# A change to a kernel

A Trainium2 kernel in raw Bass. Each change is traced through the code before it is run; then its result is given, and at the end why.

## The inputs

From the reference program:

~~~python
D_MODEL = 1024
BATCH = 1
SEQ = 256
DEPTH = 1
HEAD_DIM = 64
MOBA_HEADS = 8
NSA_HEADS = 8
NSA_KV_HEADS = 2
NSA_GROUP = NSA_HEADS // NSA_KV_HEADS
MIX_WIDTH = (MOBA_HEADS + NSA_HEADS) * HEAD_DIM
MOBA_BLOCK = 256
MOBA_TOPK = 3
NSA_CMP_LEN = 32
NSA_CMP_STRIDE = 16
NSA_SLC_BLOCK = 64
NSA_SLC_TOPN = 16
NSA_WINDOW = 512
NSA_BRANCHES = 3
N_EXPERTS = 32
TOP_K = 4
D_FF = D_MODEL
SWIGLU_LIMIT = 7.0
SWIGLU_ALPHA = 1.702
MOE_ROW_BLOCK = 256
Q_BLOCK = 64
RMS_EPS = 1e-5
NEG_BIG = -1e30
NSA_GATE_COLS = NSA_BRANCHES * NSA_HEADS
IN_COLS = 3 * MOBA_HEADS * HEAD_DIM + NSA_HEADS * HEAD_DIM + 2 * NSA_BRANCHES * NSA_KV_HEADS * HEAD_DIM + NSA_GATE_COLS
kernel_name = 'hybrid_moba_nsa_moe_alibi'
_drawn_inputs = setup_inputs
def setup_inputs(seed: int = 0) -> dict:
    key = jax.random.key(seed)
    k = jax.random.split(key, 20)
    hd, L = HEAD_DIM, NSA_CMP_LEN
    def nrm(kk, shape, scale):
        return jax.random.normal(kk, shape, jnp.float32) * scale
    return {
        'x': nrm(k[0], (BATCH, SEQ, D_MODEL), 1.0),
        'attn_norm_g': 1.0 + nrm(k[1], (DEPTH, D_MODEL), 0.02),
        'w_in': nrm(k[2], (DEPTH, D_MODEL, IN_COLS), D_MODEL ** -0.5),
        'cmp_pe_k': nrm(k[3], (DEPTH, L, hd), 0.1),
        'cmp_pe_v': nrm(k[4], (DEPTH, L, hd), 0.1),
        'cmp_w1_k': nrm(k[5], (DEPTH, L * hd, hd), (L * hd) ** -0.5),
        'cmp_w2_k': nrm(k[6], (DEPTH, hd, hd), hd ** -0.5),
        'cmp_w1_v': nrm(k[7], (DEPTH, L * hd, hd), (L * hd) ** -0.5),
        'cmp_w2_v': nrm(k[8], (DEPTH, hd, hd), hd ** -0.5),
        'w_out': nrm(k[9], (DEPTH, MIX_WIDTH, D_MODEL), MIX_WIDTH ** -0.5),
        'ffn_norm_g': 1.0 + nrm(k[10], (DEPTH, D_MODEL), 0.02),
        'w_router': nrm(k[11], (DEPTH, D_MODEL, N_EXPERTS), D_MODEL ** -0.5),
        'b_router': nrm(k[12], (DEPTH, N_EXPERTS), 0.01),
        'w_up': nrm(k[13], (DEPTH, N_EXPERTS, D_MODEL, 2 * D_FF), D_MODEL ** -0.5),
        'b_up': nrm(k[14], (DEPTH, N_EXPERTS, 2 * D_FF), 0.01),
        'w_down': nrm(k[15], (DEPTH, N_EXPERTS, D_FF, D_MODEL), D_FF ** -0.5),
        'b_down': nrm(k[16], (DEPTH, N_EXPERTS, D_MODEL), 0.01),
        'final_norm_g': 1.0 + nrm(k[17], (D_MODEL,), 0.02),
    }
def setup_inputs(seed=0):
    import zlib
    import numpy as np
    out = dict(_drawn_inputs(seed))
    spreads = {}
    factors = {'cmp_pe_k': 3.153, 'b_up': 8.0, 'b_down': 8.0, 'final_norm_g': 2.872}
    for name, (base, spread) in spreads.items():
        noise = np.random.default_rng([zlib.crc32(name.encode()), seed]).standard_normal(out[name].shape)
        drawn = base * np.exp(spread * noise) if base else spread * noise
        out[name] = __import__('jax').numpy.asarray(drawn.astype(out[name].dtype))
    for name, factor in factors.items():
        out[name] = (out[name] * factor).astype(out[name].dtype)
    return out
~~~

## The kernel

This version passes the check below. Parts that the changes do not touch are left out, as marked.

~~~python
from contextlib import ExitStack
import concourse.bass as bass
from concourse import mybir
P = 128
ALU = mybir.AluOpType
ACT = mybir.ActivationFunctionType
AX = mybir.AxisListType
F32 = mybir.dt.float32
I32 = mybir.dt.int32
U32 = mybir.dt.uint32
ds = bass.ds
TOK = 64
# ... lines 13 to 17 left out
def hybrid_layer(nc, x, attn_norm_g, w_in, cmp_pe_k, cmp_pe_v, cmp_w1_k, cmp_w2_k, cmp_w1_v, cmp_w2_v, w_out,
                 ffn_norm_g, w_router, b_router, w_up, b_up, w_down, b_down, final_norm_g, out):
    _, S, D = x.shape
    E = w_router.shape[2]
    F = w_down.shape[2]
    HD = 64
    H = 8
    G = 2
    HG = H // G
    NT = S // P
    KD = D // P
# ... lines 29 to 40 left out
    UNITS = 10
    PAIRS = UNITS // 2
# ... lines 43 to 49 left out
    UP_UNITS = 4
    DOWN_UNITS = 2
    EXPERT_UNITS = UP_UNITS + DOWN_UNITS
    HALVED = 2
    HALF_END = UNITS + EXPERT_UNITS * HALVED
    EXTRAS = (UNITS, 2 * UNITS + 1, 3 * UNITS + 2)
    slots = [("slc", 0), ("slc", 1), ("win", 0), ("win", 1), ("slc", 2), ("slc", 3), ("win", 2), ("win", 3),
             ("moba", 0), ("moba", 1), ("moba", 2), ("moba", 3)]
    NSLOT = len(slots)
# ... lines 59 to 65 stand in the diff
    ctx = ExitStack()
    with ctx:
        def sb(name, shape, dt=F32):
            return ctx.enter_context(nc.sbuf_tensor(name, shape, dt))
        def sem(name):
            return ctx.enter_context(nc.semaphore(name))
        ps = ctx.enter_context(nc.psum_tensor("ps", [P, 8, 512], F32))
        def spot(u):
# ... lines 74 to 80 stand in the diff
        mv = ring[:, spot(7), 3072:4096].rearrange("p (n d) -> p n d", n=2)
        xT = ring[:, spot(8), 0:2048].rearrange("p (k q) -> p k q", k=KD)
        tabs = ring[:, spot(8), 2048:4096].rearrange("p (h q) -> p h q", h=8)
        gfin = extra[:, 2048:3072]
        xs = extra[:, 0:2048].rearrange("p (n d) -> p n d", n=NT)
        xnT = extra[:, 0:2048].rearrange("p (k q) -> p k q", k=KD)
# ... lines 87 to 92 left out
        ident = sb("ident", [P, P])
        upper = sb("upper", [P, P])
        ones = sb("ones", [P, P])
        prm = ring[0:48, spot(7), 3072:3072 + P]
        gf_rows = ring[0:2, spot(7), 3200:3712]
        gf_rowsT = sb("gf_rowsT", [P, 4, 2])
# ... lines 99 to 103 left out
        w1k = ring[:, spot(9), 0:1024].rearrange("p (c j) -> p c j", j=HD)
        w1v = ring[:, spot(9), 1024:2048].rearrange("p (c j) -> p c j", j=HD)
        WORK = 5656
        work = sb("work", [P, WORK])
        at = [0]
# ... lines 109 to 136 left out
        at[0] = BUP_AT
        R = [carve(2 * LP * 15, 2, LP, 15) for _ in range(2)]
        hx = carve(64)
        assert at[0] <= BUP_AT + 1024
# ... lines 141 to 147 left out
        cz_r = cz.rearrange("p n (a g r c) -> p (n a) r g c", a=2, g=G, r=2)
        attention_end = at[0]
        at[0] = 0
# ... lines 151 to 154 left out
        x2T = extra[:, 2048:4096].rearrange("p (k q) -> p k q", k=KD)
        aside = work[:, 0:2048]
        av = t3
        iota_t = carve(128)
        lg = carve(72, 2, 36)
        lgx = carve(72, 2, 36)
# ... lines 161 to 166 stand in the diff
        trec = carve(2)
        M = carve(64, 2, 32)
        posp = carve(66, 2, 33)
        Wt = carve(66, 2, 33)
        assert at[0] == BUP_AT
# ... lines 172 to 174 left out
        eye2 = carve(32)
        pcol = carve(2)
        pm = carve(128, 2, 64)
        xg = carve(512)
        aT = yv.rearrange("p (a b) -> p a b", a=4)
        xgT = carve(512, 8, 64)
        dump = [xg, xgT.rearrange("p a b -> p (a b)")]
        cnt = carve(1)
        ecol = carve(1)
        more_k = carve(MORE)
        flag = carve(MORE)
# ... lines 186 to 197 stand in the diff
        cT = carve(256, 2, 128)
        br = cT[:, 0, 0:E]
        prmT = cT[:, 1, 0:48]
        gaT = prmT[:, 0:KD]
        gfT = prmT[:, KD:2 * KD]
# ... lines 203 to 205 left out
        TB = [4, 5]
        OB = [6, 7]
        XB = SB + OB
        XG, XTB = 0, 1
        UP = ps[:, 2:4, :]
        LOGITS = [7, 2]
        PLACES = [3, 5]
        OUT = [[4, 5], [6, 7]]
        x_in = [sem(f"x_in{n}") for n in range(NT)]
        win_in = {c: [sem(f"{c}_in{u}") for u in range(4 if c == "nq" else 2)] for c in CHUNKS}
        wout_in = [sem(f"wout_in{n}") for n in range(2)]
        once_in = [sem(f"once_in{u}") for u in range(UNITS + 1)]
        place_in = [sem(f"place_in{u}") for u in range(UNITS)]
# ... lines 219 to 228 left out
        eye2_ready = sem("eye2_ready")
# ... lines 230 to 251 left out
        job_done = sem("job_done")
# ... lines 253 to 272 left out
        cexp_done = sem("cexp_done")
        cp_ready = sem("cp_ready")
        half_done = sem("half_done")
# ... lines 276 to 282 stand in the diff
        x2T_ready = sem("x2T_ready")
        m_ready = sem("m_ready")
        pm0_ready = sem("pm0_ready")
# ... lines 286 to 295 left out
        xg_done = sem("xg_done")
        xg_read = sem("xg_read")
        xgT_done = sem("xgT_done")
        xgT_read = sem("xgT_read")
        bias_used = sem("bias_used")
        up_used = sem("up_used")
# ... lines 302 to 336 left out
        def out_of(slot, m):
# ... lines 338 to 340 left out
            return ps[m * HD:(m + 1) * HD, OB[i // 2], (i % 2) * S:(i % 2) * S + S]
        def job_free(eng, name):
            j = job_at[name]
            if j >= 2:
                eng.wait_ge(bank_read[j % 2], j // 2)
        def wait_job_read(eng, *names):
            for n in names:
                eng.wait_ge(bank_read[job_at[n] % 2], job_at[n] // 2 + 1)
        def job_bank(name):
            return ps[:, PJ[job_at[name] % 2], :]
        def slot_of(g):
            return spot(g - sum(x < g for x in EXTRAS))
        def single(g):
            return extra[:, :] if g in EXTRAS else ring[:, slot_of(g), :]
# ... lines 355 to 359 left out
        def loaded_by(g):
            return once_in[UNITS] if g in EXTRAS else place_in[slot_of(g)]
        def arrivals(last):
            return sum(2 if UNITS <= g < HALF_END else 1 for g in same_place(last)
# ... lines 364 to 370 stand in the diff
        def pair_loaded(m, c, i):
            return m * 48 + 16 * ((3 * (LOOPED - PAIRED) + 3 * c + i) // PAIRS + 1)
        def pair_place(i):
            return ring[:, 2 * i:2 * i + 2, :].rearrange("p a n -> p (a n)")
        block = ctx.enter_context(nc.Block())
        @block.sync
        def _(sp):
            for n in range(NT):
                sp.dma_start(xt[:, n, :], x_v[n]).then_inc(x_in[n], 16)
            def load_win(c, half, lo, n, at):
                k = slice(4 * half, 4 * half + 4)
                place = ring[:, spot(CHUNKS.index(c)), 0:KD * chunk_width[c]].rearrange("p (k n) -> p k n", k=KD)
                sp.dma_start(place[:, k, at:at + n], win_v[:, k, lo:lo + n]).then_inc(win_in[c][half], 16)
            nq = ring[:, spot(CHUNKS.index("nq")), :].rearrange("p (k n) -> p k n", k=KD)
# ... lines 385 to 397 left out
            for c, lo in (("mq", 0), ("mk", 512), ("mv", 1024)):
                for half in range(2):
                    load_win(c, half, lo, 512, 0)
            def load_unit(e, u, place, loaded):
                part = slice(u % 2 * UNIT, u % 2 * UNIT + UNIT)
                if u < UP_UNITS:
                    sp.dma_start(place, up_v[ds(e, 1), u // 2].rearrange("a p f -> p (a f)")[:, part])\
                      .then_inc(loaded, 16)
                else:
                    sp.dma_start(place, down_v[ds(e, 1)].rearrange("a p f -> p (a f)")[:, part])\
                      .then_inc(loaded, 16)
            def half_of(place, half):
                return place[:, half * UNIT // 2:(half + 1) * UNIT // 2]
            def load_half(e, u, half, at, loaded):
                part = slice(u % 2 * UNIT + half * UNIT // 2, u % 2 * UNIT + (half + 1) * UNIT // 2)
                rows = up_v[ds(e, 1), u // 2] if u < UP_UNITS else down_v[ds(e, 1)]
                sp.dma_start(at, rows.rearrange("a p f -> p (a f)")[:, part]).then_inc(loaded, 16)
            def load_pair(e, i, place, loaded):
                if i < 2:
                    sp.dma_start(place, up_v[ds(e, 1), i].rearrange("a p f -> p (a f)")).then_inc(loaded, 16)
                else:
                    sp.dma_start(place, down_v[ds(e, 1)].rearrange("a p f -> p (a f)")).then_inc(loaded, 16)
# ... lines 420 to 429 stand in the diff
                    sp.wait_ge(job_done, job_at["cm1"] + 1)
                    for h in range(2):
                        sp.dma_start(wout_moba[:, h], w_out[0, 0:512, h * 512:(h + 1) * 512]
                                     .rearrange("(i p) n -> p i n", p=P)).then_inc(wout_in[1], 16)
                sp.wait_ge(job_done, job_at[last_job_of_chunk[c]] + 1)
                if u == 0:
                    load_half(0, 0, 0, half_of(single(0), 0), once_in[0])
                    load_half(1, 5, 1, half_of(single(UNITS + 1), 1), place_in[spot(0)])
                else:
                    load_unit(0, u, single(u), once_in[u])
# ... lines 440 to 450 stand in the diff
            load_half(0, 0, 1, aside, once_in[0])
            sp.wait_ge(half_done, 3)
            load_half(1, 3, 0, half_of(single(9), 0), once_in[9])
            sp.wait_ge(half_done, 5)
            load_half(1, 3, 1, half_of(single(9), 1), once_in[9])
            load_half(1, 4, 0, half_of(extra, 0), once_in[UNITS])
            sp.wait_ge(logits_done, 2)
            load_half(1, 4, 1, half_of(extra, 1), once_in[UNITS])
            sp.wait_ge(first_half_used, 1)
            load_half(1, 5, 0, half_of(single(UNITS + 1), 0), place_in[spot(0)])
            sp.wait_ge(first_half_used, 2)
            load_half(2, 0, 0, half_of(single(UNITS + 2), 0), place_in[spot(1)])
            used(1)
            load_half(2, 0, 1, half_of(single(UNITS + 2), 1), place_in[spot(1)])
            def half_used(g):
                b, u = g // EXPERT_UNITS, g % EXPERT_UNITS
                if u < UP_UNITS:
                    sp.wait_ge(first_half_used, b * UP_UNITS + u + 1)
                else:
                    sp.wait_ge(first_down_used, b * DOWN_UNITS + u - UP_UNITS + 1)
            for g in range(UNITS + 3, HALF_END):
                half_used(user_of_place(g))
                load_half(g // EXPERT_UNITS, g % EXPERT_UNITS, 0, half_of(single(g), 0), loaded_by(g))
# ... lines 474 to 478 left out
            def load_pairs(b, c):
                for i in range(3):
                    if i == 0:
                        sp.wait_ge(up_used, b * UP_UNITS + (4 - 2 * UP_UNITS))
                    elif i == 1:
                        sp.wait_ge(down_used, b * DOWN_UNITS + (2 - 2 * DOWN_UNITS))
                    else:
                        sp.wait_ge(up_used, b * UP_UNITS + (2 - UP_UNITS))
# ... lines 487 to 523 left out
        def _(pool):
# ... lines 525 to 553 left out
            for h in range(H):
                pool.tensor_scalar(ctab[:, :, 4 * (h % HG // 2) + 2 * (h // HG) + h % 2, :], cdist, nsa_slope[h], None,
                                   ALU.mult).then_inc(ctab_ready, 1)
# ... lines 557 to 581 left out
        def _(act):
# ... lines 583 to 604 left out
            def read_job(name):
                j = job_at[name]
                act.wait_ge(job_done, j + 1)
# ... lines 608 to 648 left out
            def read_pT(s, m):
# ... lines 650 to 652 left out
                act.activation(pT[:, m, :], ps[:, TB[m], 0:3 * P], ACT.Copy).then_inc(pT_read, 1)
            for s in range(NSLOT + 1):
# ... lines 655 to 663 left out
                if s == NSLOT - 1:
                    act.wait_ge(pv_done, NSLOT - 2)
                    act.activation(oT[:, 4:6, :], ps[:, OB[0], :].rearrange("p (k q) -> p k q", k=2), ACT.Copy)\
                       .then_inc(moba01_read, 1)
                for name in jobs_of_slot.get(s, []):
                    if name in by_act:
                        read_job(name)
                    if name == "cm2":
                        for a in range(2):
                            act.dma_start(bup[a * E:a * E + E, :], b_up[0, :, a * F:(a + 1) * F]).then_inc(bup_in, 16)
# ... lines 674 to 679 left out
                        act.wait_ge(cz_ready, 1)
                        act.activation(cz_h[:, :, :, 0:NC], cz_h[:, :, :, 0:NC], ACT.Exp, scale=-1.0)\
                           .then_inc(cexp_done, 1)
# ... lines 683 to 692 stand in the diff
                    act.wait_ge(squared[0], 3 + part)
                act.activation(dump[part][:, 0:hi - lo], xt[:, n, lo:hi], ACT.Square, accum_out=sq_sum[:, j, part:part + 1])\
                   .then_inc(squared[0], 1)
            def read_x2T(n, k0, k1, bank, turned):
                act.wait_ge(xT_ps, turned)
                act.activation(x2T[:, k0:k1, n * P:(n + 1) * P],
                               ps[:, bank, 0:(k1 - k0) * P].rearrange("p (k q) -> p k q", q=P), ACT.Copy)\
                   .then_inc(x2T_ready, 1)
# ... lines 701 to 708 left out
            square_part(3, 0, 1, 0, 512)
            read_x2T(1, 0, 4, PJ[0], 7)
            act.wait_ge(part_added, 4)
# ... lines 712 to 717 stand in the diff
            def read_xg(b):
                act.wait_ge(xg_done, b + 1)
                act.activation(xg.rearrange("q (j p) -> q j p", j=4),
                               ps[:, XG, :].rearrange("q (p j) -> q j p", j=4), ACT.Copy)\
                   .then_inc(xg_read, 1)
# ... lines 723 to 725 left out
            def read_rest(b, prev):
                act.wait_ge(cT_done, b + 1)
                if prev:
                    act.wait_ge(comb_done, b)
                act.activation(cT, ps[:, XG, 0:256].rearrange("p (n q) -> p n q", n=2), ACT.Copy).then_inc(cT_read, 1)
                act.wait_ge(aT_done, b + 1)
                act.activation(aT[:, 0:2, :], UP[:, 0, 0:256].rearrange("p (a q) -> p a q", a=2), ACT.Copy,
                               scale=1.0 / ALPHA)\
                   .then_inc(aT_read, 1)
                act.wait_ge(down_used, b * DOWN_UNITS + DOWN_UNITS)
                act.activation(yv, ps[:, XG, :], ACT.Copy).then_inc(y_read, 1)
            def select(b, e):
# ... lines 738 to 744 stand in the diff
            read_xg(1)
            read_rest(0, False)
            def run(i):
                select(i + 1, i + 1)
                silu(i)
                read_xg(i + 1)
# ... lines 751 to 754 left out
            act.activation(WT, ps[2 * E:3 * E, XTB, 128:384], ACT.Copy).then_inc(wT_read, 1)
# ... lines 756 to 761 left out
            act.activation(root[:, 5:6], ident[:, 0:1], ACT.Sqrt)
# ... lines 763 to 789 left out
            for half in range(2):
                h = slice(512 * half, 512 * half + 512)
                act.wait_ge(scaled_by_g, half + 1)
                act.activation(xs[:, 0, h], xs[:, 0, h], ACT.Copy, scale=rstd[:, 4:5]).then_inc(fin_act, 1)
        @block.tensor
        def _(pe):
# ... lines 796 to 806 left out
            pe.transpose(ps[:, TB[0], 0:8], prm[0:8, :], ident[0:8, 0:8]).then_inc(prmT_ps, 1)
# ... lines 808 to 833 left out
            def job(name):
# ... lines 835 to 885 left out
                elif name == "cm2":
                    pe.wait_ge(gelu_done, 2)
                    for g in range(G):
                        pe.matmul(b[g * HD:(g + 1) * HD, 0:NC], w2k, hTk[0:HD, g * NC:(g + 1) * NC],
                                  start=True, stop=True)
                    for g in range(G):
                        t = pe.matmul(b[:, 64 + g * HD:64 + (g + 1) * HD],
                                      hTv[HD:2 * HD, g].rearrange("p a n -> p (a n)"), w2v, start=True, stop=True)
                elif kind == "cs":
# ... lines 895 to 899 left out
                elif kind == "ct":
                    pe.wait_ge(cp_ready, 1)
                    for a in range(2):
                        for n in range(NT):
                            t = pe.transpose(b[:, a * S + n * P:a * S + (n + 1) * P],
                                             cz[:, n, a * P:(a + 1) * P], ident[:, :])
                elif kind == "om":
                    n, half = int(name[2]), int(name[3])
                    pe.wait_ge(nsa_read, 2)
                    t = project(b, n, half * 512, half * 512 + 512, 0)
# ... lines 910 to 921 stand in the diff
                kind, i = slots[s]
                if kind == "moba":
                    wait_job_read(pe, "mq%d" % (i // 2), "mk%d" % (i if i >= 2 else 0))
# ... lines 925 to 934 left out
            def turn(s):
                for m in range(2):
# ... lines 937 to 939 left out
                    for k in range(3):
                        t = pe.transpose(ps[:, TB[m], k * P:(k + 1) * P],
                                         z[:, (s % 2) * 2 + m, k * P:(k + 1) * P], ident[:, :])
                    t.then_inc(pT_done, 1)
            def values(s):
# ... lines 945 to 948 left out
                first = slots[s] in (("slc", 0), ("slc", 2), ("moba", 0), ("moba", 2), ("moba", 3))
                for m in range(2):
                    pe.matmul(out_of(s, m), head_of(s, m)[2](0), pT[:, m, 0:S], start=first, stop=True,
                              skip_group_check=True)
                for m in range(2):
                    t = pe.matmul(out_of(s, m)[:, P:S], head_of(s, m)[2](1), pT[:, m, S:S + P], start=False, stop=True,
                                  skip_group_check=True)
                t.then_inc(pv_done, 1)
            def compressed_values():
                wait_job_read(pe, "ct")
                for j in range(HG):
                    t = pe.matmul(ps[:, OB[j // 2], (j % 2) * S:(j % 2) * S + S], vc[:, j % 2, :], pcT[:, j // 2, :],
                                  start=False, stop=True, skip_group_check=True)
# ... lines 962 to 975 left out
            def turn_x2(n, ks, bank, added, read):
                pe.wait_ge(part_added, added)
# ... lines 978 to 989 stand in the diff
            def gather_tile(n):
                for h in range(2):
                    t = pe.matmul(ps[h * 64:(h + 1) * 64, XG, :], pm[:, n, :], xt[:, n, h * 512:(h + 1) * 512],
                                  start=(n == 0), stop=(n == 1), skip_group_check=True)
                return t
            def gather(b, first=False):
                pe.wait_ge(pm_ready, b + 1)
                if not first:
# ... lines 998 to 1000 left out
                t.then_inc(xg_done, 1)
            def gather_turn(b):
                pe.wait_ge(xg_read, b + 1)
                for j in range(4):
                    t = pe.transpose(ps[:, XTB, j * P:(j + 1) * P], xg[:, j * P:(j + 1) * P], ident[:, :])
                t.then_inc(xgT_done, 1)
            def up_bias(b, prev):
                pe.wait_ge(sel_ready, b + 1)
                if prev:
                    pe.wait_ge(aT_read, b * 2)
                for a in range(2):
                    for h in range(2):
                        t = pe.matmul(UP[h * 64:h * 64 + 64, a, :], sel[a * E:a * E + E],
# ... lines 1014 to 1033 stand in the diff
                                              row[:, a * 64:(a + 1) * 64, h, :],
                                              start=False, stop=(k == KD - 1), skip_group_check=True)
                            if last and k == KD - 1 and a == 0:
                                t.then_inc(half_up, 1)
                        if halves and j == 0:
                            t.then_inc(first_half_used, 1)
                    t.then_inc(up_used, 1)
            def combine_turn(b, ahead):
                pe.wait_ge(pw_ready, b + 1)
                pe.wait_ge(xg_read, b + 1 + ahead)
                for n in range(NT):
                    t = pe.transpose(ps[:, XG, n * P:(n + 1) * P], pw[:, n, :], ident[:, :])
                t.then_inc(cT_done, 1)
            def act_turn(b):
                pe.wait_ge(a_ready, b + 1)
                for j in range(4):
                    t = pe.transpose(UP[:, j // 2, (j % 2) * P:(j % 2 + 1) * P], av[:, j, :],
                                     ident[:, :])
                t.then_inc(aT_done, 1)
            def down(b, unit, last=False, halves=False):
                pe.wait_ge(aT_read, b * 2 + 2)
                pe.wait_ge(cT_read, b + 1)
                for u in range(DOWN_UNITS):
                    w = unit(UP_UNITS + u)
                    for j in range(4):
                        if last and (u, j) == (1, 2):
                            pe.wait_ge(last_half_in[UP_UNITS + u], 16)
                        for h in range(2):
                            t = pe.matmul(ps[h * 64:(h + 1) * 64, XG, :],
# ... lines 1063 to 1065 left out
                                          skip_group_check=True)
# ... lines 1067 to 1078 left out
            def in_pairs(m, c):
                def unit(u):
                    i = pair_at(c, u // 2)
                    pe.wait_ge(pair_in[i], pair_loaded(m, c, u // 2))
                    return ring[:, 2 * i + u % 2, :]
                return unit
            def in_singles(b):
                def unit(u):
                    pe.wait_ge(*single_in(EXPERT_UNITS * b + u))
                    return single(EXPERT_UNITS * b + u)
                return unit
# ... lines 1090 to 1100 left out
            def tables(b):
                pe.wait_ge(xgT_read, b + 1)
# ... lines 1103 to 1122 left out
            def down_bias():
                pe.wait_ge(late_in, 16)
                for n in range(NT):
                    for h in range(2):
                        pe.matmul(ps[:, OUT[n][h], :], WT[:, n * P:(n + 1) * P], bd[:, h * 512:(h + 1) * 512],
                                  start=False, stop=True, skip_group_check=True)
            def residual():
                for n in range(NT):
                    for h in range(2):
                        pe.matmul(ps[:, OUT[n][h], :], ident[:, :], xt[:, n, h * 512:(h + 1) * 512],
                                  start=False, stop=True, skip_group_check=True)
# ... lines 1134 to 1157 stand in the diff
            pe.wait_ge(m_ready, 2)
            pe.matmul(ps[:, PLACES[1], 0:E], upper[:], M[:, 1, :], start=False, stop=True).then_inc(pos_done, 1)
            keep_warm(2)
# ... lines 1161 to 1169 stand in the diff
            gather_turn(1)
            down(0, in_singles(0), halves=True)
            up(1, True, in_singles(1), halves=True)
            gather(2)
            combine(0, first=True)
            combine_turn(1, 1)
            act_turn(1)
            gather_turn(2)
            down(1, in_singles(1), halves=True)
            for b in range(2, LOOPED):
                run(b, in_singles(b) if b < PAIRED else in_pairs(0, b - LOOPED), halves=b < HALVED)
# ... lines 1181 to 1183 left out
            for b in range(TAIL, E - 1):
# ... lines 1185 to 1189 left out
                run(b, in_pairs((b - LOOPED) // CYCLE, (b - LOOPED) % CYCLE) if b < LATE else in_singles(b), table_read)
            last = in_singles(E - 1)
            up(E - 1, True, last, last=True)
# ... lines 1193 to 1198 left out
            with pe.If(more > 0):
                with pe.Fori(0, more) as o:
                    def over(u):
                        late = max(f for f in range(EXPERT_UNITS * E) if f not in EXTRAS and slot_of(f) == spot(6 + u))
                        pe.wait_ge(place_in[spot(6 + u)], o * 16 + (16 + 16 * arrivals(late)))
# ... lines 1204 to 1212 left out
        def _(dve):
# ... lines 1214 to 1229 left out
            def read_xT(b):
                n, half = b // 2, b % 2
                dve.wait_ge(xT_ps, b + 1)
                dve.tensor_tensor(xT[:, 4 * half:4 * half + 4, n * P:(n + 1) * P],
                                  ps[:, XB[b], :].rearrange("p (k q) -> p k q", k=4),
                                  gaT[:, 4 * half:4 * half + 4].unsqueeze(2).broadcast_to([P, 4, P]),
                                  ALU.mult).then_inc(xT_ready[half], 1)
# ... lines 1237 to 1245 left out
            dve.tensor_scalar(ident[:], cols, lane[:, 0:1], None, ALU.is_equal).then_inc(ident_ready, 1)
# ... lines 1247 to 1254 left out
            dve.tensor_tensor(rdiag, ident[:].unsqueeze(1).broadcast_to([P, NT, P]),
                              rstd[:, 0:2].unsqueeze(2).broadcast_to([P, NT, P]), ALU.mult).then_inc(rdiag_ready, 1)
            dve.wait_ge(prmT_ps, 2)
            dve.tensor_copy(prmT[:, 8:48], ps[:, TB[0], 8:48]).then_inc(prmT_ready, 1)
            dve.tensor_copy(gf_rowsT[:], ps[:, TB[0], 48:56].rearrange("p (j u) -> p j u", j=4)).then_inc(prmT_ready, 1)
# ... lines 1260 to 1263 left out
            for q in range(4):
                dve.tensor_tensor(xnT[:, 2 * q:2 * q + 2, :], xT[:, 2 * q:2 * q + 2, :],
                                  rrow.unsqueeze(1).broadcast_to([P, 2, S]), ALU.mult).then_inc(xnT_ready, 1)
            dve.wait_ge(job_done, job_at["nq0"] + 1)
            dve.scalar_tensor_tensor(out=nqT[:, 0:2, :], in0=job_bank("nq0").rearrange("p (a q) -> p a q", a=2),
                                     scalar=-HD ** -0.5, in1=rrow.unsqueeze(1).broadcast_to([P, 2, S]),
                                     op0=ALU.mult, op1=ALU.mult).then_inc(bank_read[0], 1)
            def gelu_tail():
# ... lines 1272 to 1275 left out
                dve.tensor_tensor(hTk[k, 0:30], hsq[k, 0:30], hx[k, 0:30], ALU.mult).then_inc(gelu_done, 1)
# ... lines 1277 to 1284 left out
            def compressed_softmax():
# ... lines 1286 to 1297 left out
                dve.tensor_tensor(cv, cv, crec.unsqueeze(3).broadcast_to([P, 2, H, NC]), ALU.mult).then_inc(cp_ready, 1)
# ... lines 1299 to 1324 left out
            for s in range(NSLOT + 1):
                if s == NSLOT - 2:
                    dve.wait_ge(router_in, 32)
                    dve.tensor_tensor(wr, wr, gfT.unsqueeze(2).broadcast_to([P, KD, E]), ALU.mult).then_inc(router_in, 1)
# ... lines 1329 to 1348 left out
                for name in jobs_of_slot.get(s, []):
# ... lines 1350 to 1352 left out
                    if name == "kcvc":
                        dve.wait_ge(job_done, j + 1)
# ... lines 1355 to 1365 left out
                    if name == "cm1":
                        dve.wait_ge(job_done, j + 1)
# ... lines 1368 to 1371 left out
                        dve.tensor_tensor(ht[:, 0:30], hsq[:, 0:30], hx[:, 0:30], ALU.mult).then_inc(gelu_t, 1)
                    if name == "cs":
                        dve.wait_ge(job_done, j + 1)
# ... lines 1375 to 1387 left out
                    if name[:2] == "om":
                        dve.wait_ge(job_done, j + 1)
                        add(int(name[2]), int(name[3]), PJ[j % 2]).then_inc(read, 1)
            pieces = ((0, 0, 512, 2), (0, 512, 1024, 3), (1, 0, 512, 4), (1, 512, 768, 5), (1, 768, 1024, 6))
            def add_piece(i):
                n, lo, hi, bank = pieces[i]
# ... lines 1394 to 1396 left out
            def top_of(n):
                dve.wait_ge(logits_done, n + 1)
                link(dve.scalar_tensor_tensor(out=lg[:, n, 0:E], in0=ps[:, LOGITS[n], 0:E],
                                              scalar=rstd[:, 2 + n:3 + n], in1=br, op0=ALU.mult, op1=ALU.add))
# ... lines 1401 to 1405 left out
            def place_of(n):
                dve.wait_ge(m_ready, n + 1)
                dve.wait_ge(pos_done, n + 1)
                link(dve.scalar_tensor_tensor(out=posp[:, n, 0:E], in0=ps[:, PLACES[n], 0:E],
                                              scalar=1.0, in1=M[:, n, :], op0=ALU.add, op1=ALU.mult))
            def pick_tile(n, place):
                return dve.tensor_scalar(pm[:, n, :], iota_t[:, 0:TOK], place(n), rstd[:, 2 + n:3 + n],
                                         ALU.is_equal, ALU.mult)
            def listed(e):
                return lambda n: posp[:, n, ds(e, 1)]
            add_piece(0)
            add_piece(1)
            mean(2, ((0, 4),))
# ... lines 1419 to 1424 stand in the diff
            dve.wait_ge(part_added, 5)
            dve.tensor_tensor_reduce(dump[1][:, 256:512], xt[:, 1, 768:1024], xt[:, 1, 768:1024], 1.0, 0.0,
                                     ALU.mult, ALU.add, sq_sum[:, 3, 2:3]).then_inc(squared[1], 1)
# ... lines 1428 to 1434 left out
            dve.tensor_tensor(tdiff, lg[:, :, 0:E], top[:, :, 0:1].broadcast_to([P, 2, E]), ALU.subtract)\
# ... lines 1436 to 1440 left out
            def weigh(b, e, place):
                for n in range(NT):
                    t = dve.tensor_scalar(pw[:, n, :], iota_t, place(n), Wt[:, n, ds(e, 1)], ALU.is_equal, ALU.mult)
                t.then_inc(pw_ready, 1)
            def read_xgT(b):
                dve.wait_ge(xgT_done, b + 1)
                dve.tensor_tensor(xgT.rearrange("p (h j) t -> p j h t", h=2),
                                  ps[:, XTB, :].rearrange("p (j h t) -> p j h t", j=4, h=2),
                                  gf_rowsT[:].unsqueeze(3).broadcast_to([P, 4, 2, 64]),
                                  ALU.mult).then_inc(xgT_read, 1)
            up_pairs = UP.rearrange("q a (p j w) -> q w j (a p)", j=4, w=2)
            def swiglu(b):
                dve.wait_ge(up_used, b * UP_UNITS + UP_UNITS)
# ... lines 1454 to 1457 left out
                dve.scalar_tensor_tensor(out=av, in0=t3, scalar=1.0, in1=t2, op0=ALU.add, op1=ALU.mult)\
                   .then_inc(a_ready, 1)
            def swiglu_last(b):
                lo, hi = slice(0, 64), slice(64, P)
                dve.wait_ge(half_up, 1)
                dve.tensor_scalar(t1[:, :, lo], up_pairs[:, 0][:, :, lo], 7.0, None, ALU.min).then_inc(last_swi, 1)
                dve.tensor_scalar(t3[:, :, lo], up_pairs[:, 1][:, :, lo], 7.0, -7.0, ALU.min, ALU.max)\
                   .then_inc(last_swi, 1)
                dve.wait_ge(up_used, b * UP_UNITS + UP_UNITS)
                dve.tensor_scalar(t1[:, :, hi], up_pairs[:, 0][:, :, hi], 7.0, None, ALU.min).then_inc(swi, 1)
                dve.tensor_scalar(t3[:, :, hi], up_pairs[:, 1][:, :, hi], 7.0, -7.0, ALU.min, ALU.max).then_inc(swi, 1)
                dve.wait_ge(last_swi, 2)
                dve.wait_ge(last_sig, 1)
                dve.scalar_tensor_tensor(out=av[:, :, lo], in0=t3[:, :, lo], scalar=1.0, in1=t2[:, :, lo],
                                         op0=ALU.add, op1=ALU.mult).then_inc(last_swi, 1)
# ... lines 1473 to 1475 left out
                dve.scalar_tensor_tensor(out=av[:, :, hi], in0=t3[:, :, hi], scalar=1.0, in1=t2[:, :, hi],
                                         op0=ALU.add, op1=ALU.mult).then_inc(a_ready, 1)
            def read_aT(b):
                dve.wait_ge(aT_done, b + 1)
# ... lines 1480 to 1491 stand in the diff
            link(dve.reciprocal(trec, tsum))
            dve.tensor_tensor(Wt[:, :, 0:E], texp, trec.unsqueeze(2).broadcast_to([P, 2, E]), ALU.mult)\
               .then_inc(w_ready, 1)
            dve.wait_ge(xg_done, 1)
# ... lines 1496 to 1503 left out
            dve.wait_ge(xg_done, 2)
# ... lines 1505 to 1508 left out
            def listing(i):
                dve.wait_ge(cT_done, i)
                weigh(i, i, listed(i))
                dve.wait_ge(xg_done, i + 1)
# ... lines 1513 to 1522 left out
            def over_ranks():
# ... lines 1524 to 1532 left out
                dve.tensor_scalar(Re[0:E], Rk[0:E], ecol[0:E], None, ALU.mult).then_inc(rsel_ready, 1)
# ... lines 1534 to 1556 left out
            with dve.If(more > 0):
                with dve.Fori(0, more) as o:
                    e = dve.value_load(ovi[0:1, ds(o, 1)], min_val=0, max_val=E - 1)
                    dve.wait_ge(xg_done, o + E)
# ... lines 1561 to 1573 left out
            def scale_by_g(half):
                h = slice(512 * half, 512 * half + 512)
                dve.wait_ge(squared[0], 7 + half)
                dve.tensor_tensor(xs[:, 0, h], total(0, half), gfin[:, h], ALU.mult).then_inc(scaled_by_g, 1)
            def finish(half):
                h = slice(512 * half, 512 * half + 512)
                dve.scalar_tensor_tensor(out=xs[:, 1, h], in0=total(1, half), scalar=rstd[:, 5:6],
                                         in1=gfin[:, h], op0=ALU.mult, op1=ALU.mult).then_inc(fin_dve, 1)
# ... lines 1582 to 1608 left out
~~~

## The check

Each version is built for the chip and then run in the instruction-level simulator with its race detector on. The run must end, and the outputs must be finite and agree with the reference within bounds. A version can fail by a data race, a semaphore race, a deadlock, NaN or inf, wrong values, a read of memory that it has not written, or a refusal by the build. The simulator fills memory that was never written with NaN and refuses most reads of bytes that still belong to an earlier tile. The race detector takes semaphore waits and drains, with what follows from them, as order. Queue order serves between TensorE's matmuls and transposes, except in the row-tile case below; on another engine it does not order a compute instruction's write after an earlier compute instruction's read, whatever the distance. It also counts as data races, when nothing orders them, two engines on one PSUM bank and 32-partition quadrant, reads included; two matmuls from different row tiles of one tiling mode into one bank and quadrant; and two Pool instructions in which different Q7 cores both read or both write the same 16 partitions, the cores being counted from each operand's start partition. A wait on an engine's compute instruction covers its earlier compute instructions. Most reads of SBUF or PSUM bytes last written under another tensor's name are refused, padding included.

## Change 1, to the kernel above

~~~diff
--- before.py
+++ after.py
@@ -59,7 +59,7 @@
     NSA_SLOTS = 8
     pre_jobs = ["nq0", "kskw", "vn0"]
     jobs_of_slot = {0: ["vn1", "nq1"], 1: ["kcvc"], 2: ["mq0"], 3: ["mk0", "cm1"], 4: ["mv0", "cm2"], 5: ["mv1", "cs"],
-                    6: ["mq1"], 7: ["mk2", "ct"], 8: ["mk3"], 9: ["om00"], 10: ["om01"], 11: ["om10"], 12: ["om11"]}
+                    6: ["mq1"], 7: ["mk2", "ct"], 8: ["mk3"], 9: ["om00"], 10: ["om10"], 11: ["om01"], 12: ["om11"]}
     jobs = pre_jobs + [n for s in sorted(jobs_of_slot) for n in jobs_of_slot[s]]
     job_at = {n: i for i, n in enumerate(jobs)}
     last_job_of_chunk = {"vn": "vn1", "nq": "nq1", "kk": "kcvc", "mv": "mv1", "mq": "mq1", "mk": "mk3"}
@@ -74,7 +74,7 @@
             return (u + UNITS - 1) % UNITS
         ring = sb("ring", [P, UNITS, UNIT])
         extra = sb("extra", [P, UNIT])
-        wout_nsa = ring[:, spot(6), :].rearrange("p (k d) -> p k d", k=4)
+        wout_nsa = ring[:, spot(6), :].rearrange("p (h k d) -> p h k d", h=2, k=4)
         wout_moba = ring[:, spot(9), :].rearrange("p (h k d) -> p h k d", h=2, k=4)
         mqT, mkT, nqT = (ring[:, spot(7), i * 1024:(i + 1) * 1024].rearrange("p (a q) -> p a q", a=4)
                          for i in range(3))
@@ -161,6 +161,7 @@
         WT = work[2 * E:3 * E, at[0] - 144:at[0] + 112]
         top = carve(16, 2, 8)
         top4 = carve(16, 2, 8)
+        splits = [None, work[:, at[0]:at[0] + P]]
         tdiff = carve(64, 2, 32)
         texp = carve(64, 2, 32)
         tsum = carve(2)
@@ -186,12 +187,14 @@
         nflag = carve(1)
         rank = carve(MORE)
         iota_o = carve(NOV)
+        split0 = work[:, at[0]:at[0] + P]
         Rsel = carve(MORE * NOV, MORE, NOV)
         Rk = carve(NOV)
         Re = carve(NOV)
         Rb = carve(NOV)
         ovt = carve(2 * NOV + 1)
         ovi = carve(2 * NOV + 1).bitcast(I32)
+        splits[0] = split0
         at[0] = max(at[0], attention_end)
         pw = carve(256, 2, 128)
         wr = pw.rearrange("p n t -> p (n t)").rearrange("p (k e) -> p k e", e=E)
@@ -276,7 +279,11 @@
         table_done = sem("table_done")
         first_half_used = sem("first_half_used")
         first_down_used = sem("first_down_used")
+        first_copied = sem("first_copied")
+        first_turned = sem("first_turned")
         first_xgT = sem("first_xgT")
+        columns_done = sem("columns_done")
+        columns_read = [sem(f"columns_read{n}") for n in range(2)]
         logits_done = sem("logits_done")
         td_ready = sem("td_ready")
         te_ready = sem("te_ready")
@@ -364,7 +371,7 @@
                        if UNITS <= g <= last and not EXPERT_UNITS * PAIRED <= g < EXPERT_UNITS * LATE)
         def single_in(g):
             if g < UNITS:
-                return once_in[g], 32 if g in (0, 8, UNITS - 1) else 16
+                return once_in[g], 32 if g in (0, 6, 8, UNITS - 1) else 16
             return loaded_by(g), 16 * arrivals(g)
         def pair_at(c, i):
             return (slot_of(EXPERT_UNITS * LOOPED) // 2 + 3 * c + i) % PAIRS
@@ -420,10 +427,11 @@
             sp.dma_start(wr, w_router.rearrange("o (k p) e -> p (o k) e", p=P)).then_inc(router_in, 16)
             sp.dma_start(br, b_router[0:1, :].partition_broadcast(P).rearrange("p o e -> p (o e)"))\
               .then_inc(router_in, 16)
-            for g in range(G):
-                sp.dma_start(wout_nsa[g * HD:(g + 1) * HD],
-                             w_out[0, 512 + g * 256:512 + (g + 1) * 256, :].rearrange("(j d) n -> d j n", d=HD))\
-                  .then_inc(wout_in[0], 16)
+            for h in range(2):
+                for g in range(G):
+                    sp.dma_start(wout_nsa[g * HD:(g + 1) * HD, h],
+                                 w_out[0, 512 + g * 256:512 + (g + 1) * 256, h * 512:(h + 1) * 512]
+                                 .rearrange("(j d) n -> d j n", d=HD)).then_inc(wout_in[0], 16)
             for u, c in enumerate(CHUNKS):
                 if c == "mv":
                     load_half(1, 2, 0, half_of(single(8), 0), once_in[8])
@@ -440,11 +448,13 @@
             def used(g):
                 b, u = g // EXPERT_UNITS, g % EXPERT_UNITS
                 if u < UP_UNITS:
-                    sp.wait_ge(up_used, b * UP_UNITS + u + 1)
+                    sp.wait_ge(up_used, b * UP_UNITS + u + (b > 0))
                 else:
                     sp.wait_ge(down_used, b * DOWN_UNITS + u - UP_UNITS + 1)
+            sp.wait_ge(job_done, job_at["om10"] + 1)
+            load_half(1, 0, 0, half_of(single(6), 0), once_in[6])
             sp.wait_ge(job_done, job_at["om11"] + 1)
-            load_unit(1, 0, single(6), once_in[6])
+            load_half(1, 0, 1, half_of(single(6), 1), once_in[6])
             sp.wait_ge(pv_done, NSLOT)
             load_unit(1, 1, single(7), once_in[7])
             load_half(1, 2, 1, half_of(single(8), 1), once_in[8])
@@ -683,10 +693,10 @@
             act.wait_ge(pv_done, NSLOT)
             act.activation(oT[:, 7, :], ps[:, SB[1], 0:S], ACT.Copy).then_inc(moba3_read, 1)
             act.activation(root[:, 5:6], ident[:, 0:1], ACT.Sqrt)
-            for a in range(2):
+            for a in range(4):
                 act.activation(eye2[a * E:a * E + E, :], ident[a * E:a * E + E, a * E:a * E + E], ACT.Copy)\
                    .then_inc(eye2_ready, 1)
-            act.wait_ge(eye2_ready, 2)
+            act.wait_ge(eye2_ready, 4)
             act.activation(sel[0:2 * E], eye2[0:2 * E, 0:1].broadcast_to([2 * E, TOK]), ACT.Copy).then_inc(sel_ready, 1)
             def square_part(j, part, n, lo, hi):
                 if j == 3:
@@ -712,6 +722,8 @@
             square_part(3, 1, 1, 512, 768)
             read_x2T(1, 4, 6, PJ[1], 8)
             read_x2T(1, 6, 8, PJ[0], 9)
+            act.wait_ge(columns_done, 2)
+            act.activation(splits[1], ps[:, LOGITS[1], P:2 * P], ACT.Copy).then_inc(columns_read[1], 1)
             take_root(3)
             act.wait_ge(td_ready, 1)
             act.activation(texp, tdiff, ACT.Exp).then_inc(te_ready, 1)
@@ -738,7 +750,9 @@
                 act.wait_ge(bias_used, b)
                 act.activation(sel[0:2 * E], eye2[0:2 * E, ds(e, 1)].broadcast_to([2 * E, TOK]), ACT.Copy)\
                    .then_inc(sel_ready, 1)
-            read_xg(0)
+            act.wait_ge(xg_done, 1)
+            act.activation(xg.rearrange("q (j p) -> q j p", j=4)[:, 0::2],
+                           ps[:, XG, :].rearrange("q (p j) -> q j p", j=4)[:, 0::2], ACT.Copy).then_inc(xg_read, 1)
             act.activation(root[:, 5:6], ident[:, 0:1], ACT.Silu)
             select(1, 1)
             silu(0)
@@ -910,12 +924,12 @@
                 t.then_inc(job_done, 1)
             def project(dst, n, lo, hi, k0, done=None):
                 for k in range(k0, k0 + 4):
-                    pe.wait_ge(wout_in[k // 4], 32)
+                    pe.wait_ge(wout_in[k // 4], 32 if k >= 4 else 64)
                     if k >= 4:
                         pe.wait_ge({4: moba01_read, 5: moba01_read, 6: moba2_read, 7: moba3_read}[k], 1)
                     t = pe.matmul(dst, oT[:, k, n * P:(n + 1) * P],
-                                  wout_nsa[:, k, lo:hi] if k < 4 else
-                                  wout_moba[:, lo // 512, k % 4, lo % 512:lo % 512 + hi - lo],
+                                  (wout_nsa if k < 4 else wout_moba)[:, lo // 512, k % 4,
+                                                                     lo % 512:lo % 512 + hi - lo],
                                   start=(k == k0), stop=(k == k0 + 3), skip_group_check=True)
                 return t
             def scores(s):
@@ -978,12 +992,23 @@
                 if read:
                     pe.wait_ge(x2T_ready, read)
                 transposes(xt, n, ks, bank)
+            def columns(n, ks, ready, end):
+                pe.wait_ge(x2T_ready, ready)
+                for k in ks:
+                    g = k % 4 * E
+                    t = pe.matmul(ps[g:g + E, LOGITS[n], P:2 * P], wr[:, k, :], x2T[:, k, n * P:(n + 1) * P],
+                                  start=(k < 4), stop=(k + 4 >= end), skip_group_check=True)
+                return t
             def route(n, ks, ready):
                 pe.wait_ge(x2T_ready, ready)
                 for k in ks:
-                    t = pe.matmul(ps[:, LOGITS[n], 0:E], x2T[:, k, n * P:(n + 1) * P], wr[:, k, :],
-                                  start=(k == 0), stop=(k == KD - 1), skip_group_check=True)
-                return t
+                    pe.matmul(ps[:, LOGITS[n], 0:E], x2T[:, k, n * P:(n + 1) * P], wr[:, k, :],
+                              start=(k == ks[0]), stop=False, skip_group_check=True)
+            def fold(n, start):
+                pe.wait_ge(columns_read[n], 1)
+                pe.wait_ge(eye2_ready, 4)
+                pe.matmul(ps[:, LOGITS[n], 0:E], splits[n], eye2[:, :], start=start, stop=True, skip_group_check=True)\
+                  .then_inc(logits_done, 1)
             def keep_warm(n):
                 for _ in range(n):
                     pe.matmul(ps[:, OUT[0][0], 0:P], ident[:, :], ones[:], start=True, stop=True)
@@ -1014,20 +1039,29 @@
                                       bup[a * E:a * E + E, :].rearrange("e (p h x) -> e p h x", h=2, x=8)[:, :, h, :],
                                       start=True, stop=False, skip_group_check=True)
                 t.then_inc(bias_used, 1)
-            def up(b, prev, unit, first=False, last=False, halves=False):
-                if not first:
-                    up_bias(b, prev)
-                pe.wait_ge(*((first_xgT, 1) if first else (xgT_read, b + 1)))
+            def up_first(unit):
+                for i, k in enumerate((0, 2, 3, 4, 5, 6, 7, 1)):
+                    if i < 3:
+                        pe.wait_ge(first_xgT, i + 1)
+                    elif k == 5:
+                        pe.wait_ge(xgT_read, 1)
+                    row = aside if k == 1 else unit(k // 2)[:, k % 2 * 2 * F:(k % 2 + 1) * 2 * F]
+                    row = row.rearrange("k (p h x) -> k p h x", h=2, x=8)
+                    for a in range(2):
+                        for h in range(2):
+                            t = pe.matmul(UP[h * 64:h * 64 + 64, a, :], xgT[:, k, :], row[:, a * 64:(a + 1) * 64, h, :],
+                                          start=False, stop=(k == 1), skip_group_check=True)
+                    t.then_inc(first_half_used if k % 2 == 0 else up_used, 1)
+            def up(b, prev, unit, last=False, halves=False):
+                up_bias(b, prev)
+                pe.wait_ge(xgT_read, b + 1)
                 for u in range(UP_UNITS):
-                    if first and u == 2:
-                        pe.wait_ge(xgT_read, b + 1)
                     w = unit(u)
                     for j in range(2):
                         k = 2 * u + j
                         if last and k == KD - 1:
                             pe.wait_ge(last_half_in[u], 16)
-                        row = aside if first and k == 1 else w[:, j * 2 * F:(j + 1) * 2 * F]
-                        row = row.rearrange("k (p h x) -> k p h x", h=2, x=8)
+                        row = w[:, j * 2 * F:(j + 1) * 2 * F].rearrange("k (p h x) -> k p h x", h=2, x=8)
                         for a in range(2):
                             for h in range(2):
                                 t = pe.matmul(UP[h * 64:h * 64 + 64, a, :], xgT[:, k, :],
@@ -1134,24 +1168,26 @@
             project(ps[:, 2, :], 0, 0, 512, 4).then_inc(half_done, 1)
             project(ps[:, 3, :], 0, 512, 1024, 4).then_inc(half_done, 1)
             project(ps[:, 4, :], 1, 0, 512, 4).then_inc(half_done, 1)
-            wait_job_read(pe, "om10", "om11")
+            wait_job_read(pe, "om01", "om11")
             turn_x2(0, range(0, 4), PJ[0], 1, 0)
             turn_x2(0, range(4, 8), PJ[1], 2, 0)
             project(ps[:, 5, 0:256], 1, 512, 768, 4).then_inc(half_done, 1)
             pe.wait_ge(router_in, 33)
-            route(0, range(0, 4), 1)
-            route(0, range(4, 8), 2).then_inc(logits_done, 1)
+            columns(0, range(0, 4), 1, 8)
+            columns(0, range(4, 8), 2, 8).then_inc(columns_done, 1)
             turn_x2(1, range(0, 4), PJ[0], 3, 1)
+            fold(0, True)
             project(ps[:, 6, 0:256], 1, 768, 1024, 4).then_inc(half_done, 1)
             turn_x2(1, range(4, 6), PJ[1], 4, 2)
-            route(1, range(0, 4), 3)
+            columns(1, range(0, 4), 3, 6)
             pe.wait_ge(m_ready, 1)
             pe.wait_ge(const_ready, 7)
             pe.matmul(ps[:, PLACES[0], 0:E], upper[:], M[:, 0, :], start=True, stop=True).then_inc(pos_done, 1)
             pe.matmul(ps[:, PLACES[1], 0:E], ones[:], M[:, 0, :], start=True, stop=False)
             turn_x2(1, range(6, 8), PJ[0], 5, 3)
-            route(1, range(4, 6), 4)
-            route(1, range(6, 8), 5).then_inc(logits_done, 1)
+            columns(1, range(4, 6), 4, 6).then_inc(columns_done, 1)
+            route(1, range(6, 8), 5)
+            fold(1, False)
             pe.wait_ge(bup_in, 32)
             pe.wait_ge(pm0_ready, 1)
             gather_tile(0)
@@ -1161,9 +1197,13 @@
             pe.wait_ge(pm_ready, 1)
             gather_tile(1).then_inc(xg_done, 1)
             up_bias(0, False)
-            gather_turn(0)
-            keep_warm(3)
-            up(0, False, in_singles(0), first=True, halves=True)
+            pe.wait_ge(xg_read, 1)
+            for i, j in enumerate((0, 2, 3, 1)):
+                if i == 2:
+                    pe.wait_ge(first_copied, 1)
+                pe.transpose(ps[:, XTB, j * P:(j + 1) * P], xg[:, j * P:(j + 1) * P], ident[:, :])\
+                  .then_inc(first_turned if i < 3 else xgT_done, 1)
+            up_first(in_singles(0))
             gather(1, first=True)
             combine_turn(0, 1)
             act_turn(0)
@@ -1419,6 +1459,8 @@
             add_piece(2)
             invert(2)
             add_piece(3)
+            dve.wait_ge(columns_done, 1)
+            dve.tensor_copy(splits[0], ps[:, LOGITS[0], P:2 * P]).then_inc(columns_read[0], 1)
             dve.wait_ge(iotas_ready, IOTAS)
             top_of(0)
             add_piece(4)
@@ -1480,12 +1522,15 @@
                 dve.tensor_scalar(aT[:, 2:4, :], UP[:, 1, 0:256].rearrange("p (a q) -> p a q", a=2), 1.0 / ALPHA, None,
                                   ALU.mult)\
                    .then_inc(aT_read, 1)
-            for half in range(2):
-                dve.wait_ge(xgT_done, 1)
-                dve.tensor_tensor(xgT[:, 4 * half:4 * half + 4, :],
-                                  ps[:, XTB, :].rearrange("p (j h t) -> p j h t", j=4, h=2)[:, :, half, :],
-                                  gf_rowsT[:, :, half:half + 1].broadcast_to([P, 4, TOK]),
-                                  ALU.mult).then_inc((first_xgT, xgT_read)[half], 1)
+            dve.wait_ge(xg_done, 1)
+            dve.tensor_copy(xg.rearrange("q (j p) -> q j p", j=4)[:, 1::2],
+                            ps[:, XG, :].rearrange("q (p j) -> q j p", j=4)[:, 1::2]).then_inc(first_copied, 1)
+            for i, j in enumerate((0, 2, 3, 1)):
+                dve.wait_ge(*((first_turned, i + 1) if i < 3 else (xgT_done, 1)))
+                dve.tensor_tensor(xgT.rearrange("p (h j) t -> p j h t", h=2)[:, j],
+                                  ps[:, XTB, j * P:(j + 1) * P].rearrange("p (h t) -> p h t", h=2),
+                                  gf_rowsT[:, j, :].unsqueeze(2).broadcast_to([P, 2, TOK]),
+                                  ALU.mult).then_inc(first_xgT if i < 3 else xgT_read, 1)
             dve.wait_ge(te_ready, 1)
             link(dve.tensor_tensor(texp, texp, M, ALU.mult))
             link(dve.tensor_reduce(tsum, texp, AX.X, ALU.add))
~~~

### Trace

1. Hunks in order.
- Jobs: `om10` moves to slot 10, `om01` to slot 11.
- `wout_nsa` becomes `[P, 2, 4, 512]` in `spot(6)`.
- `splits[1]` aliases `tdiff` and `texp`, 128 columns of `work`.
- `splits[0]` aliases `work` from `Rsel` on, 128 columns.
- New semaphores: `first_copied`, `first_turned`, `columns_done`, `columns_read[0..1]`.
- `single_in(6)` waits for 32.
- `wout_nsa` loads in four DMAs on `wout_in[0]`.
- `used(g)` lowers its `up_used` count for `b == 0`; unit 6 loads in halves after `om10` and `om11`.
- `eye2` is built on four quadrants, `eye2_ready` reaches 4.
- ScalarE copies `ps[:, 2, 128:256]` to `splits[1]`.
- ScalarE copies only `j = 0, 2` of bank `XG` to `xg`.
- `project` waits 64 on `wout_in[0]` and indexes by half.
- New `columns`, `fold`; `route` keeps two matmuls; banks 7 and 2.
- New `up_first`; `up` loses `first`.
- The TensorE sequence calls `columns` and `fold`.
- The first gather's transposes into `XTB` increment one by one.
- VectorE copies `ps[:, 7, 128:256]` to `splits[0]`.
- VectorE copies `j = 1, 3` of bank `XG`, then reads `XTB` piece by piece.

2. Jobs and `wout_nsa`. The list has 3 + 12 jobs before slot 9: `vn1`=3, `nq1`=4, `kcvc`=5, `mq0`=6, `mk0`=7, `cm1`=8, `mv0`=9, `cm2`=10, `mv1`=11, `cs`=12, `mq1`=13, `mk2`=14, `ct`=15, `mk3`=16. That is 14 jobs after the first three, so `om00`=17, `om10`=18, `om01`=19, `om11`=20. Banks alternate by `j % 2`: `om01` uses `PJ[1]`, `om11` uses `PJ[0]`, and `wait_job_read(pe, "om01", "om11")` names the last user of each. `om00` and `om10` have `half = 0` and read `wout_nsa[:, 0]`, columns 0:2048 of the unit. `sp.wait_ge(job_done, job_at["om10"] + 1)` waits for 19 and then overwrites `half_of(single(6), 0)`, the same columns; `om01` and `om11` read columns 2048:4096. Two loads of 16 give the 32 in `single_in`. Four DMAs of 16 give the 64 in `project`, the full count, so no partial sum meets it.

3. `used(g)`. `up_first` runs `k` = 0, 2, 3, 4, 5, 6, 7, 1. `first_half_used` counts 1..4 at `k` = 0, 2, 4, 6; `up_used` counts 1..4 at `k` = 3, 5, 7, 1. `used(1)` waits `up_used >= 0 + 1 + 0 = 1`, reached at `k = 3`, the second half of unit 1. `used(2)` waits 2 (`k = 5`), `used(3)` waits 3 (`k = 7`). `swiglu(0)` waits 4, the last group. For `b = 1`, `u = 0` the count is 5, as before. The totals per expert are unchanged.

4. `columns` and `fold`. For `n = 0`, `k = 0..3` write `ps[g:g+32, 7, 128:256]` with `g` = 0, 32, 64, 96 and `start=True`; `k = 4..7` add. `lhsT` is `wr[:, k, :]`, 128 by 32, so each is a column tile of one row tile. The Trainium skill, page "PSUM — Partial Sum Buffer", states that a first matmul clears bits only on the quadrants it writes, so the four groups are independent. `fold(0, True)` forms `splits[0].T @ eye2`, summing the four quadrants per token into columns 0:32. It waits `columns_read[0]`, and `top_of(0)` waits `logits_done`. For `n = 1`, `k = 0..5` go by columns, `route(1, range(6, 8), 5)` starts columns 0:32 and `fold(1, False)` adds: all eight `k` are counted.

5. Is bank 2 shared without order? ScalarE runs `act.wait_ge(columns_done, 2)` and reads `ps[:, 2, 128:256]`. TensorE, after that increment, runs `route(1, range(6, 8), 5)` into `ps[:, 2, 0:32]`, all quadrants. Its only wait is `x2T_ready >= 5`, incremented by `read_x2T(1, 6, 8, PJ[0], 9)`, which precedes the copy on ScalarE. `columns_read[1]` is waited only in `fold`, after `route`. So once `x2T_ready` is 5, the copy and the two `route` matmuls are both free, on one bank and all four quadrants. No printed line orders them. This is a bank conflict under the check's rule.

6. Is bank `XG = 0` read by two engines at once? ScalarE: `act.wait_ge(xg_done, 1)`, then the read of `ps[:, XG, :]...[:, 0::2]`. VectorE: `dve.wait_ge(xg_done, 1)`, then `tensor_copy` from `ps[:, XG, :]...[:, 1::2]`. Both span 128 partitions and both are released by `gather_tile(1).then_inc(xg_done, 1)`. VectorE does not wait on `xg_read` there, and `first_copied` is waited only by TensorE. The ScalarE instruction before is the `texp` Exp with `te_ready`; VectorE waits `te_ready` only after its loop, and that Exp precedes the read in any case. The same skill page states that ScalarE and VectorE reads of one bank and quadrant collide even on disjoint columns. Two unordered readers stand on bank 0.

7. Bank `XTB = 1`. TensorE transposes `j = 0` (`first_turned` 1), `j = 2` (2), then after `first_copied` `j = 3` (3) and `j = 1` (`xgT_done` 1). VectorE waits `first_turned >= 1` and reads columns 0:128 of bank 1. The transposes of `j` = 2, 3, 1 write the same bank on all partitions and wait on no `first_xgT`. The first trip's read is unordered with three later writes; the second trip (`first_turned >= 2`) with two; the third with one; only the last trip follows all writes. A third conflict.

8. `up_first` data waits. Trip `j` writes `xgT` slices `j` and `j + 4`: {0, 4}, {2, 6}, {3, 7}, {1, 5}. `k = 0` waits 1, `k = 2` waits 2, `k = 3` waits 3, covering 4, 6, 7; `k = 5` waits `xgT_read` 1, covering 1. Every slice is written before its matmul.

9. Aliases in `work`. `tdiff` is written after `top_of(1)`, which waits `logits_done >= 2` from `fold(1)`, the reader of `splits[1]`; `texp` follows `td_ready`. All are views of the one tensor `work`. The sizes `MORE` and `NOV` and the first writers of `Rsel` are left out, so the extent of `splits[0]` is not judged. `eye2` is a 32-column carve with all 128 partitions, written at starts 0, 32, 64, 96; `fold` waits for 4.

10. Cycles. `fold(0)` needs `columns_read[0]`, which VectorE gives after `add_piece(3)`; bank 5's projection is issued before `columns(0, ...)`, so that piece does not depend on `fold`. `fold(1)` needs the ScalarE copy, which needs `columns_done` 2 and `xT_ps` 9, both issued earlier on TensorE. No cycle shows.

11. Weighing. Counts, values and waits for data close. Three unordered PSUM bank sharings remain, each independent of the schedule since the detector goes by waits: bank 2 (`route` against the `splits[1]` copy) is met first, then bank 0, then bank 1. The version should fail by a data race.

Verdict before the run: it fails with a data race (chance of passing: 4 in 100).

### Result

The version failed with a data race.

~~~text
PsumBankConflict: PSUM bank conflict (core 0): PE WRITE(ps) and the earlier Activation READ(ps) both use PSUM bank 2, partitions 0-31, and nothing orders them: the earlier instruction is Activation instruction #130 and engine PE is only synchronized with Activation instructions through #129.
Prior Instruction I-781 : ACT Activation wait:S[columns_done]>=2 out=[dt.float32@work_set+2352:[[5656, 128], [1, 128]]] in=[dt.float32@ps_set+1152:[[4096, 128], [1, 128]], 0, 1, 0] func=ActivationFunctionType.Copy  update:S[columns_read1]++1
Current Instruction I-2009 :  PE Matmult wait:S[x2T_ready]>=5 out=[dt.float32@ps_set+1024:[[4096, 128], [1, 32]]] in=[dt.float32@work_set+5325:[[5656, 128], [1, 32]], dt.float32@extra_set+3712:[[4096, 128], [1, 128]]] start_tensor_calc=True stop_tensor_calc=False tile_size=(128, 128) tile_position=(0, 0) 
~~~

## Why change 1 failed

Another version passed the same check. Against the failing version (the hunks that bear on the fault; one other is left out):

~~~diff
--- before.py
+++ after.py
@@ -212,6 +212,8 @@
         XG, XTB = 0, 1
         UP = ps[:, 2:4, :]
         LOGITS = [7, 2]
+        COLUMNS = [7, 4]
+        FIRST = [4, 5, 6, 7]
         PLACES = [3, 5]
         OUT = [[4, 5], [6, 7]]
         x_in = [sem(f"x_in{n}") for n in range(NT)]
@@ -723,7 +725,7 @@
             read_x2T(1, 4, 6, PJ[1], 8)
             read_x2T(1, 6, 8, PJ[0], 9)
             act.wait_ge(columns_done, 2)
-            act.activation(splits[1], ps[:, LOGITS[1], P:2 * P], ACT.Copy).then_inc(columns_read[1], 1)
+            act.activation(splits[1], ps[:, COLUMNS[1], P:2 * P], ACT.Copy).then_inc(columns_read[1], 1)
             take_root(3)
             act.wait_ge(td_ready, 1)
             act.activation(texp, tdiff, ACT.Exp).then_inc(te_ready, 1)
@@ -751,8 +753,10 @@
                 act.activation(sel[0:2 * E], eye2[0:2 * E, ds(e, 1)].broadcast_to([2 * E, TOK]), ACT.Copy)\
                    .then_inc(sel_ready, 1)
             act.wait_ge(xg_done, 1)
-            act.activation(xg.rearrange("q (j p) -> q j p", j=4)[:, 0::2],
-                           ps[:, XG, :].rearrange("q (p j) -> q j p", j=4)[:, 0::2], ACT.Copy).then_inc(xg_read, 1)
+            for i in range(2):
+                act.activation(xg.rearrange("q (j p) -> q j p", j=4)[:, i::2],
+                               ps[:, XG, :].rearrange("q (p j) -> q j p", j=4)[:, i::2], ACT.Copy)\
+                   .then_inc((first_copied, xg_read)[i], 1)
             act.activation(root[:, 5:6], ident[:, 0:1], ACT.Silu)
             select(1, 1)
             silu(0)
@@ -996,7 +1000,7 @@
                 pe.wait_ge(x2T_ready, ready)
                 for k in ks:
                     g = k % 4 * E
-                    t = pe.matmul(ps[g:g + E, LOGITS[n], P:2 * P], wr[:, k, :], x2T[:, k, n * P:(n + 1) * P],
+                    t = pe.matmul(ps[g:g + E, COLUMNS[n], P:2 * P], wr[:, k, :], x2T[:, k, n * P:(n + 1) * P],
                                   start=(k < 4), stop=(k + 4 >= end), skip_group_check=True)
                 return t
             def route(n, ks, ready):
@@ -1197,11 +1201,11 @@
             pe.wait_ge(pm_ready, 1)
             gather_tile(1).then_inc(xg_done, 1)
             up_bias(0, False)
-            pe.wait_ge(xg_read, 1)
+            pe.wait_ge(first_copied, 1)
             for i, j in enumerate((0, 2, 3, 1)):
                 if i == 2:
-                    pe.wait_ge(first_copied, 1)
-                pe.transpose(ps[:, XTB, j * P:(j + 1) * P], xg[:, j * P:(j + 1) * P], ident[:, :])\
+                    pe.wait_ge(xg_read, 1)
+                pe.transpose(ps[:, FIRST[j], 0:P], xg[:, j * P:(j + 1) * P], ident[:, :])\
                   .then_inc(first_turned if i < 3 else xgT_done, 1)
             up_first(in_singles(0))
             gather(1, first=True)
@@ -1522,13 +1526,10 @@
                 dve.tensor_scalar(aT[:, 2:4, :], UP[:, 1, 0:256].rearrange("p (a q) -> p a q", a=2), 1.0 / ALPHA, None,
                                   ALU.mult)\
                    .then_inc(aT_read, 1)
-            dve.wait_ge(xg_done, 1)
-            dve.tensor_copy(xg.rearrange("q (j p) -> q j p", j=4)[:, 1::2],
-                            ps[:, XG, :].rearrange("q (p j) -> q j p", j=4)[:, 1::2]).then_inc(first_copied, 1)
             for i, j in enumerate((0, 2, 3, 1)):
                 dve.wait_ge(*((first_turned, i + 1) if i < 3 else (xgT_done, 1)))
                 dve.tensor_tensor(xgT.rearrange("p (h j) t -> p j h t", h=2)[:, j],
-                                  ps[:, XTB, j * P:(j + 1) * P].rearrange("p (h t) -> p h t", h=2),
+                                  ps[:, FIRST[j], 0:P].rearrange("p (h t) -> p h t", h=2),
                                   gf_rowsT[:, j, :].unsqueeze(2).broadcast_to([P, 2, TOK]),
                                   ALU.mult).then_inc(first_xgT if i < 3 else xgT_read, 1)
             dve.wait_ge(te_ready, 1)
~~~

The message names bank 2, which is `LOGITS[1]`. After `act.wait_ge(columns_done, 2)`, ScalarE copies `ps[:, LOGITS[1], P:2 * P]` into `splits[1]` (I-781). TensorE follows `columns(1, range(4, 6), 4, 6).then_inc(columns_done, 1)` with `route(1, range(6, 8), 5)`, whose matmul I-2009 writes `ps[:, LOGITS[n], 0:E]` at offset 2 × 512 = 1024; the copy reads 1024 + 128 = 1152. Its wait `x2T_ready >= 5` is met by `read_x2T(1, 6, 8, PJ[0], 9)`, Activation #129; the copy is #130. `columns_read[1]` is waited on only in `fold`, after `route`.

The deciding rule comes from the Trainium skill, page "PSUM — Partial Sum Buffer", and the message agrees: two engines must not use one bank and quadrant at once, even on disjoint columns. Before the change bank 2 had no such copy, and `top_of` read it behind `logits_done`.

The repair adds `COLUMNS = [7, 4]` and points `columns` and the copy at it, so the copy reads bank 4 while `route` writes bank 2. That is a cure. TensorE waits on `part_added >= 3` and `x2T_ready >= 3` ahead of `columns(1, ...)`; that the first covers the read of bank 4 in `add_piece(2)` rests on its left-out body and on the pass. On a chip an overlap raises `PSUM_COLLISION` and can corrupt the copied logits, by that page.

The trace in hindsight. Step 5 decided it, naming the reported pair, bank and wait. The conflicts of steps 6 and 7 were not reached by this run. The passing version has neither: ScalarE alone copies bank `XG`, and the transposes go to `FIRST = [4, 5, 6, 7]`. Step 2 says "The list has 3 + 12 jobs before slot 9"; the count is 3 + 14, as its own listing gives, and indices 17 to 20 stand. Step 10 rested on the left-out body of `add_piece`. The doubt in step 9 about `splits[0]` is eased, since no printed hunk of the passing version changes that alias, though one hunk is left out.

To carry over. When a change places a second result in spare columns of a PSUM bank and has ScalarE or VectorE copy it out, list the TensorE matmuls and transposes into that bank and the same quadrants issued after the releasing increment, and check that each follows a wait that covers the copy, such as one on the copy's semaphore or on a later compute instruction of its engine. Disjoint columns give no protection within one bank and quadrant.
